# A change to a kernel

A Trainium2 kernel in raw Bass. Each change is traced through the code before it is run; then its result is given, and at the end why.

## The inputs

From the reference program:

~~~python
D_MODEL = 1024
BATCH = 1
SEQ = 512
DEPTH = 2
HEAD_DIM_ATTN = 64
N_HEADS_SB = 8
N_HEADS_DIL = 8
WIDTH_SB = N_HEADS_SB * HEAD_DIM_ATTN
WIDTH_DIL = N_HEADS_DIL * HEAD_DIM_ATTN
ATTN_WIDTH = WIDTH_SB + WIDTH_DIL
DIL_CONFIGS = ((128, 1), (512, 4), (2048, 16))
Q_BLOCK = 128
NUM_BUCKETS = 32
MAX_DISTANCE = 2048
N_HEADS_MLSTM = 8
HEAD_DIM_MLSTM = D_MODEL // N_HEADS_MLSTM
MLSTM_WIDTH = N_HEADS_MLSTM * HEAD_DIM_MLSTM
MLSTM_CHUNK = 128
CONV_WIDTH = 4
FORGET_BIAS_LO = 3.0
FORGET_BIAS_HI = 6.0
D_FF = 2816
N_EVEN = (DEPTH + 1) // 2
N_ODD = DEPTH // 2
EPS = 1e-6
RMS_EPS = 1e-6
LN_EPS = 1e-5
MIX_WIDTH = D_MODEL
POOL_WIDTH = MIX_WIDTH // 2
POOL_WINDOWS = (2, 4, 8, 16)
POOL_GROUPS = len(POOL_WINDOWS)
POOL_GROUP_DIM = POOL_WIDTH // POOL_GROUPS
SSM_WIDTH = MIX_WIDTH - POOL_WIDTH
SSM_GROUP_DIM = 16
SSM_GROUPS = SSM_WIDTH // SSM_GROUP_DIM
SSM_STATE = 64
DT_MIN = 0.001
DT_MAX = 0.1
CONV_CHANNELS = D_MODEL
CONV_KERNEL = 31
N_EVEN_2 = (DEPTH + 1) // 2
def setup_inputs(seed=0):
    out = dict(first_inputs(seed))
    for name, value in second_inputs(seed + 1).items():
        if name != "x":
            out[name + "_2"] = value
    return out
def setup_inputs(seed=0):
    import zlib
    import numpy as np
    out = dict(_drawn_inputs(seed))
    spreads = {}
    factors = {'mlstm_head_g': 21.919,
     'even_norm_2': 3.741,
     'pool_scale_2': 7.115,
     'ssm_log_dt_2': 41.688,
     'ssm_a_re_2': 64.0,
     'ssm_a_im_2': 37.752,
     'ssm_b_re_2': 55.376,
     'ssm_b_im_2': 50.432,
     'ssm_c_re_2': 54.648,
     'ssm_c_im_2': 51.72,
     'odd_norm_2': 4.361,
     'conv_b_2': 22.722,
     'conv_ln_g_2': 18.569,
     'conv_ln_b_2': 51.012}
    for name, (base, spread) in spreads.items():
        noise = np.random.default_rng([zlib.crc32(name.encode()), seed]).standard_normal(out[name].shape)
        drawn = base * np.exp(spread * noise) if base else spread * noise
        out[name] = jnp.asarray(drawn.astype(out[name].dtype))
    for name, factor in factors.items():
        out[name] = (out[name] * factor).astype(out[name].dtype)
    return out
~~~

## The kernel

This version passes the check below. Parts that the changes do not touch are left out, as marked.

~~~python
from contextlib import ExitStack
import numpy as np
import concourse.bass as bass
from concourse import mybir
F32 = mybir.dt.float32
F32R = mybir.dt.float32r
ALU = mybir.AluOpType
ACT = mybir.ActivationFunctionType
AX = mybir.AxisListType
P = 128
T = 512
D = 1024
KD = D // P
# ... lines 14 to 17 left out
RING = 4
SLOT = KD * P
AHEAD = RING - 1
HEADS = 8
EPS_RMS = 1e-6
EPS_LN = 1e-5
# ... lines 24 to 29 stand in the diff
STEP = 4
CH = 2 * 16
NCH = T // STEP
TWO_PI = 6.2831845
ROUND = 12582912.0
NEG = -1e30
# ... lines 36 to 39 left out
for _name, _kinds in (("ffn0", "f"), ("attn", "a"), ("ffn1", "f"), ("ffn2", "f"), ("mlstm", "m"),
                      ("ffn3", "f"), ("even", "e"), ("odd", "o")):
    SECTIONS += {
        "f": [(_name + ".gu", 2 * KF), (_name + ".dn", len(DN) * KD)],
        "a": [("attn.qk", 16), ("attn.v", 8), ("attn.out", 8)],
        "m": [("mlstm.qk", 16), ("mlstm.v", 8), ("mlstm.o", 8), ("mlstm.out", 8)],
        "e": [("even.in", 16), ("even.glu", 4), ("even.out", 8)],
# ... lines 47 to 56 left out
SPLIT = {}
# ... lines 58 to 60 left out
    SPLIT[_name] = _c
# ... lines 62 to 71 left out
EVENT = {"ffn0.pre": 0, "odd.pre": 2 * len(POSTS) + 1, "odd.ln": 2 * len(POSTS) + 2, "final": 2 * len(POSTS) + 3}
# ... lines 73 to 78 left out
VEC = {}
# ... lines 80 to 83 left out
    VEC[_name] = _c
    _c += _n
NVEC = _c
# ... lines 87 to 101 left out
def build(nc, x_in, weights, vecs, consts, rel_bias, buckets, w_gates, pool_w, bst, cst, scratch, turn, park, out):
    ctx = ExitStack()
    with ctx:
# ... lines 105 to 111 left out
        X, XH, XL, HF, MIX = 0, 4096, 8192, 12288, 16384
        RAW = MIX + 24576
        WH = RAW + RING * SLOT
# ... lines 115 to 118 left out
        xh = chunks(place("xh", XH, 4096, F32R)[:, :])
        xl = chunks(place("xl", XL, 4096, F32R)[:, :])
        xs = place("xs", XH, 8192)
        xh_f = xh.bitcast(F32)
# ... lines 123 to 129 left out
        wh = chunks(place("wh", WH, RING * SLOT, F32R)[:, :], SLOT)
        wl = chunks(place("wl", RAW, RING * SLOT, F32R)[:, :], SLOT)
# ... lines 132 to 137 left out
        vec = sb("vecs", (NVEC + 7) // 8 * 8)[:, 0:NVEC]
# ... lines 139 to 152 left out
        negones = sb("negones", P)
        eps = sb("eps", 8)
        inv_d = sb("inv_d", 8)[:, 0:1]
# ... lines 156 to 158 left out
        def unused():
            spare_next[0] += 1
            return spare_cols[:, spare_next[0] - 1:spare_next[0]]
        x_sq, root, rate_post, rate_pre, both = (cols[:, 4 * j:4 * j + 4] for j in range(5))
        gauge = chunks(xs[:, :])
        gauge_mix = chunks(region0(0, 16 * T))
        gauge0 = chunks(region0(0, 8 * T))
# ... lines 166 to 187 left out
        lin = [banks[:, i, :] for i in range(4)]
        ps_n = banks[:, 7, :]
        w_loaded = [sem(f"w_loaded{i}") for i in range(RING)]
        x_loaded = [sem(f"x_loaded{i}") for i in range(KD)]
# ... lines 192 to 203 left out
        x_squared = sem("x_squared")
        fresh_ready = sem("fresh_ready")
        blocks_done = sem("blocks_done")
        tiles_freed = sem("tiles_freed")
        gate_act = sem("gate_act")
        in_loaded = sem("in_loaded")
        consts_loaded = sem("consts_loaded")
# ... lines 211 to 223 left out
        xn_ready = sem("xn_ready")
        x_high = sem("x_high")
        scaled = sem("scaled")
        x_ready = sem("x_ready")
# ... lines 228 to 258 left out
        w_hi = sem("w_hi")
        w_split = sem("w_split")
        t_ready = sem("t_ready")
        hi_ready = sem("hi_ready")
# ... lines 263 to 323 left out
        o_n = sem("o_n")
        o_s = sem("o_s")
        o_sum = sem("o_sum")
        o_total = sem("o_total")
        o_pair = sem("o_pair")
# ... lines 329 to 334 stand in the diff
        def high_part(act, name, s, k=0):
            if isinstance(k, int) and BLK[name] + k + s + AHEAD >= BLOCKS:
                return
            slot = (s + AHEAD) % RING
            act.wait_ge(w_loaded[slot], 16 * (BLK[name] // RING + (s + AHEAD) // RING + 1) + 4 * k)
            act.activation(wh[:, slot, :], raw[:, slot, :], ACT.Copy).then_inc(w_hi, 1)
        def low_part(pool, name, s, k=0):
            if isinstance(k, int) and BLK[name] + k + s + AHEAD >= BLOCKS:
                return
            slot = (s + AHEAD) % RING
            pool.wait_ge(w_hi, BLK[name] + s + AHEAD + 1 + k)
            pool.tensor_tensor(wl[:, slot, :], raw[:, slot, :], wh_f[:, slot, :],
                               ALU.subtract).then_inc(w_split, 1)
        def first_high(act, b):
            act.wait_ge(w_loaded[b], 16)
            act.activation(wh[:, b, :], raw[:, b, :], ACT.Copy).then_inc(w_hi, 1)
        def first_low(eng, b):
            eng.wait_ge(w_hi, b + 1)
            eng.tensor_tensor(wl[:, b, :], raw[:, b, :], wh_f[:, b, :], ALU.subtract).then_inc(w_split, 1)
        def low_parts(pool, name, begun=False):
            if begun:
                for s in range(1, 4):
                    low_part(pool, name, s)
            with pool.Fori(1 if begun else 0, NBLK[name] // 4) as i:
                for s in range(4):
                    low_part(pool, name, s, 4 * i)
        def split_high(act, key, section=None, chunks_=range(KD)):
            for c in chunks_:
                act.wait_ge(t_ready, TNO[key] + c + 1)
                act.activation(xh[:, c, :], hf[:, c, :], ACT.Copy).then_inc(hi_ready, 1)
                if c == 4 and section:
# ... lines 366 to 372 stand in the diff
                if c == 4 and section:
                    low_part(pool, section, 0)
        DT, XR, PHI, R_, EM, SER, MASK, E1, SI, S2, CO, NR, NI, KRE, KIM, DEN, TA, TB = range(0, 288, 16)
        NMX, LSUM, RL = 288, 296, 304
        def col(c, n=16):
# ... lines 378 to 383 left out
        def strip_tensor(pe):
            pe.wait_ge(prep, 1)
            pe.wait_ge(strip_line, 32)
            for half in range(2):
                last = pe.matmul(banks[0:HEADS, 4 + half, 0:320], rb[0:LB, :],
                                 bk[0:LB, 320 * half:320 * half + 320], start=True, stop=True)
            last.then_inc(prep_pe, 1)
        def strip_scalar(act):
            act.wait_ge(prep_pe, 1)
            act.activation(lines[0:HEADS, :].rearrange("p (a n) -> p a n", a=2),
                           banks[0:HEADS, 4:6, 0:320], ACT.Copy).then_inc(prep_act, 1)
# ... lines 395 to 403 left out
        def rates_scalar(act):
            act.activation(col(DT), vec[:, VEC["log_dt"]:VEC["log_dt"] + 16], ACT.Exp).then_inc(prep_exp, 1)
            act.wait_ge(prep, PHASES_MADE)
            act.activation(col(E1), col(XR), ACT.Exp).then_inc(prep_exp, 1)
            act.activation(col(SI), col(PHI), ACT.Sin, scale=TWO_PI).then_inc(prep_exp, 1)
            act.activation(col(S2), col(PHI), ACT.Sin, scale=TWO_PI / 2).then_inc(prep_exp, 1)
# ... lines 410 to 415 left out
        def prep_vector(dve):
# ... lines 417 to 420 left out
            dve.memset(negones[:, :], -1.0).then_inc(tiles_freed, FREE0)
            dve.memset(unused(), 0.0).then_inc(h_lo, 2)
            dve.memset(unused(), 0.0).then_inc(h_mul, 2)
        def credits_vector(dve):
            dve.memset(unused(), 0.0).then_inc(conv_act, 2)
        def halve_vector(dve):
            for c in (8, 40, 56, 88):
                dve.tensor_scalar(vec[:, c:c + 8], vec[:, c:c + 8], 0.5, None, ALU.mult).then_inc(halved, 1)
# ... lines 429 to 470 left out
        def evac(eng, name, n, fn):
            with eng.Fori(0, n // 4) as i:
                for m in range(4):
                    high_part(eng, name, m, 4 * i)
                    eng.wait_ge(blocks_done, BLK[name] + m + 1 + 4 * i)
# ... lines 476 to 503 left out
        def values_out(act, half):
            act.wait_ge(blocks_done, BLK["attn.v"] + 4 * half + 4)
            act.wait_ge(tiles_freed, FREE0 + TILE["attn.v"] + 4 * half)
            for t in range(4):
                act.activation((va, vd)[half][:, t, :], banks[:, 4 + t, :], ACT.Copy,
                               scale=rate_pre[:, t:t + 1]).then_inc(tiles_freed, 1)
        def attention_in_scalar(act):
            for c in range(16):
                if c:
                    high_part(act, "attn.qk", c % 4, c - c % 4)
                if c == 4:
                    act.wait_ge(mask_loaded, 16)
                    act.wait_ge(xn_ready, SPLIT["attn"] + 8)
                    act.activation(ident_r, ident, ACT.Copy).then_inc(mask_turned, 1)
# ... lines 518 to 1172 left out
        def piece_vector(dve, i):
# ... lines 1174 to 1182 left out
            if kind == 0:
# ... lines 1184 to 1189 left out
                dve.scalar_tensor_tensor(two, one, 0.25, two, ALU.add, ALU.subtract).then_inc(piece_made, 1)
# ... lines 1191 to 1196 left out
            part = slice(4 * CH * b, 4 * CH * (b + 1))
# ... lines 1198 to 1220 left out
        def piece_scalar(act, i):
            one, two = piece_pair(i)
            act.wait_ge(piece_made, i + 1)
            if i < 4:
                act.activation(one, one, ACT.Sin, scale=TWO_PI)
                act.activation(two, two, ACT.Sin, scale=TWO_PI).then_inc(piece_sin, 1)
# ... lines 1227 to 1233 left out
        def tables_back(sp):
            for slot in range(3):
                sp.wait_ge(piece_out[slot], 64)
            for q, dst in enumerate((sin_f, cos_f)):
                parked_piece(sp, 0, q, dst, tables_in)
        def lag_b_back(sp):
            sp.wait_ge(xn_ready, SPLIT["even"] + KD)
            for q in range(2):
                parked_piece(sp, 1, q, lag_bf[q], lag_b_in)
        def lag_c_back(sp):
            sp.wait_ge(s_in, 4)
            for q in range(2):
                parked_piece(sp, 2, q, lag_f[q], lag_c_in)
        def even_in_tensor(pe, first_three):
            name = "even.in"
            def dense(m):
                pe.wait_ge(w_split, BLK[name] + m + 1)
                if m >= 4:
                    pe.wait_ge(tiles_freed, FREE0 + TILE[name] + m - 3)
# ... lines 1253 to 1324 left out
        def even_tensor(pe):
            for g in range(4):
                pe.wait_ge(e_pool, g + 1)
                pe.wait_ge(y_taken, 4)
                if g >= 2:
                    pe.wait_ge(t_ready, TNO["even.y"] + g - 1)
                pe.matmul(banks[:, 4 + g % 2, :], pw[:, P * g:P * (g + 1)], r_pool[g], start=True,
                          stop=True).then_inc(e_pm, 1)
            pe.wait_ge(tiles_freed, FREE0 + TILE["even.glu"])
# ... lines 1334 to 1340 stand in the diff
                        pe.matmul(lin[2 * b + vg], wl[:, b, tile], y_hi[:, k, :], start=False, stop=False)
            for b in range(2):
                for k in range(4):
                    pe.wait_ge(xn_ready, SPLIT["glu"] + k + 1)
                    for vg in range(2):
                        tile = slice(P * (4 * vg + k), P * (4 * vg + k + 1))
                        last = pe.matmul(lin[2 * b + vg], wh[:, b, tile], y_lo[:, k, :], start=False, stop=(k == 3))
                last.then_inc(blocks_done, 1)
            for b in range(2, 4):
                pe.wait_ge(w_split, BLK["even.glu"] + b + 1)
                pe.wait_ge(tiles_freed, FREE0 + TILE["even.glu"] + 2 * b - 2)
# ... lines 1352 to 1355 left out
                last.then_inc(blocks_done, 1)
        def even_scalar(act):
            for m in range(16):
                if m:
                    high_part(act, "even.in", m % 4, m - m % 4)
                act.wait_ge(blocks_done, BLK["even.in"] + m + 1)
                if m < 4:
                    act.activation(uin[:, m, :].rearrange("p (s c) -> p c s", s=STEP),
                                   lin[m].rearrange("p (c s) -> p c s", s=STEP), ACT.Copy).then_inc(tiles_freed, 1)
                elif m < 8:
                    act.activation(uin[:, m, :], lin[m % 4], ACT.Copy).then_inc(tiles_freed, 1)
                else:
                    act.activation(zin[:, m - 8, :], lin[m % 4], ACT.Silu).then_inc(tiles_freed, 1)
                if m in (4, 5):
                    for g in range(4 * m - 16, 4 * m - 12):
                        half, q, r = g // 4, g // 2 % 2, g % 2
                        act.wait_ge(b_turned, g + 1)
                        act.activation(lag_f[q][:, T * (2 * half + r):T * (2 * half + r + 1)],
                                       banks[:, 4 + 2 * q + r, :], ACT.Copy).then_inc(b_taken, 1)
                if m == 11:
                    for g in range(4):
                        act.wait_ge(k_made, g + 1)
                        act.activation(toep_f[0:CH, T * g:T * (g + 1)], banks[0:CH, 4 + g, :],
                                       ACT.Copy).then_inc(k_taken, 1)
# ... lines 1380 to 1383 left out
                if m == 12:
                    for b in range(4):
                        act.wait_ge(y_made, b + 1)
                        act.activation(ut_f[:, T * b:T * (b + 1)], banks[:, 4 + b, :], ACT.Copy).then_inc(y_taken, 1)
# ... lines 1388 to 1391 left out
            for c in range(4):
                act.wait_ge(t_ready, TNO["glu"] + c + 1)
                act.activation(y_hi[:, c, :], uin[:, c, :], ACT.Copy).then_inc(hi_ready, 1)
            for b in range(4):
                high_part(act, "even.glu", b)
                if b >= 2:
                    act.wait_ge(tiles_freed, FREE0 + TILE["even.glu"] + 2 * b - 2)
                act.wait_ge(blocks_done, BLK["even.glu"] + b + 1)
# ... lines 1400 to 1404 left out
        def squares_between(act, n, section):
            act.activation(unused(), inv_d, ACT.Sqrt)
            for c in range(KD + 1):
                if c:
                    act.wait_ge(tiles_freed, FREE0 + TILE[section] + c)
                    act.activation(hf[:, c - 1, :], x[:, c - 1, :], ACT.Square).then_inc(x_squared, 1)
                if c < KD:
                    high_part(act, section, c % 4, c - c % 4)
        def residual(dve, name, nxt):
            for c in range(KD + 1):
                if c < KD:
                    dve.wait_ge(blocks_done, BLK[name] + c + 1)
# ... lines 1417 to 1419 left out
        def add_square(dve, name, c):
            dve.wait_ge(x_squared, 8 * {"ffn0.pre": 0, "odd.pre": 1, "final": 2}[name] + c + 1)
# ... lines 1422 to 1426 left out
        def even_vector(dve):
# ... lines 1428 to 1430 left out
            for b in range(4):
# ... lines 1432 to 1448 left out
                tt(bi, bi, q2, ALU.subtract).then_inc(s_step, 1)
# ... lines 1450 to 1462 left out
                tt(state[0][:, cols], br, q1, ALU.subtract).then_inc(s_step, 1)
# ... lines 1464 to 1467 left out
            dve.wait_ge(tiles_freed, FREE0 + TILE["even.in"] + 8)
            for g, w in enumerate((2, 4, 8, 16)):
# ... lines 1470 to 1482 left out
                tt(u_g[:, 0:16], src[:, 0:16], u_g[:, 0:16], ALU.subtract).then_inc(e_pool, 1)
# ... lines 1484 to 1493 left out
            for b in range(4):
# ... lines 1495 to 1498 left out
                dve.wait_ge(tiles_freed, FREE0 + TILE["even.glu"] + 2 * b + 2)
                tt(hf[:, 4 + b, :], hf[:, 4 + b, :], zin[:, 4 + b, :], ALU.mult).then_inc(t_ready, 1)
            residual(dve, "even.out", "odd.pre")
# ... lines 1502 to 1506 left out
        def even_pool(pool):
            for s in range(1, 4):
                low_part(pool, "even.in", s)
            pool.memset(toep_f, 0.0)
            pool.tensor_copy(by_tile(dec_f), gain[:, DECAY:DECAY + NSTATE_T].unsqueeze(2)
                             .to_broadcast([P, NSTATE_T, NCH])).then_inc(decay_set, 1)
            pool.wait_ge(decay_set, 1)
            pool.memset(by_tile(dec_f)[:, :, 0:1], 0.0).then_inc(decay_set, 1)
            with pool.Fori(1, 4) as i:
# ... lines 1516 to 1522 stand in the diff
                if s == 0:
                    split_low(pool, "even.y", chunks_=range(4))
            split_low(pool, "even.y", chunks_=range(4, KD))
            low_parts(pool, "even.out")
        def turn_u(sp):
            for b in range(4):
                sp.wait_ge(tiles_freed, FREE0 + TILE["even.in"] + b + 1)
                sp.dma_start(turn[0, P * b:P * (b + 1), :], uin[:, b, :]).then_inc(u_out, 16)
            sp.wait_ge(u_out, 64)
            for s in range(STEP):
                sp.dma_start(by_tile(ut_f)[CH * s:CH * (s + 1), :, :],
# ... lines 1534 to 1558 left out
        def park_chunk(sp, c):
            sp.wait_ge(g_mul, c + 1)
            sp.dma_start(parked(c), gpad[:, c, 0:WIDE]).then_inc(g_parked, 16)
        def shifted(sp, c):
            sp.wait_ge(g_parked, 16 * (c + 1))
            if c >= 2:
                sp.wait_ge(pe_taps, c - 1)
# ... lines 1566 to 1569 left out
        def odd_in_tensor(pe, first_three):
# ... lines 1571 to 1583 left out
            for b in range(3, len(ODD)):
# ... lines 1585 to 1587 left out
                pe.wait_ge(w_split, BLK["odd.in"] + b + 1)
                if b >= 4:
                    pe.wait_ge(tiles_freed, FREE0 + TILE["odd.in"] + b - 3)
# ... lines 1591 to 1594 left out
        def odd_tensor(pe):
            event = EVENT["odd.ln"]
            for c in range(0, KD, 2):
                pe.wait_ge(o_pair, c // 2 + 1)
                mm = col_sum(pe, wide_sums[1], gpad[:, c, 0:T], c == 0, c == KD - 2)
            mm.then_inc(cols_summed, 1)
            spread_rate(pe, event, rate_post, 7)
        def odd_scalar(act):
            act.wait_ge(o_v, 1)
            def tap_products(c):
# ... lines 1605 to 1607 left out
                for j in range(TAPS_POOL):
                    tap = CONV_K - TAPS_POOL + j
                    act.activation(taps[c % 2][j], gpad[:, c, tap:tap + T], ACT.Copy,
                                   scale=conv_weight(c, tap)).then_inc(tap_prod, 1)
            def keep_pe_sum(c):
# ... lines 1613 to 1616 left out
                act.activation(pe_sum[c % 2], banks[:, 6 + c % 2, :], ACT.Identity,
                               bias=vec[:, bias:bias + 1]).then_inc(pe_kept, 1)
            for b, (kind, c) in enumerate(ODD):
# ... lines 1620 to 1628 left out
                if b == len(ODD) - 1:
                    for other in range(KD):
                        act.wait_ge(o_cen, other + 1)
                        act.activation(gpad[:, other, 0:T], cc[:, other, :], ACT.Square).then_inc(squares, 1)
                act.wait_ge(blocks_done, BLK["odd.in"] + b + 1)
# ... lines 1634 to 1640 left out
            act.activation(root, sums[1], ACT.Sqrt, bias=eps[:, 1:2]).then_inc(root_ready, 1)
            act.activation(unused(), inv_d, ACT.Silu)
            for c in range(KD + 1):
                if c < KD:
                    act.wait_ge(o_n, c + 1)
                    b = VEC["ln_b"] + c
                    act.activation(cc[:, c, :], cc[:, c, :], ACT.Silu, bias=vec[:, b:b + 1]).then_inc(o_s, 1)
                if c:
                    act.wait_ge(t_ready, TNO["odd.y"] + c)
                    act.activation(xh[:, c - 1, :], hf[:, c - 1, :], ACT.Copy).then_inc(hi_ready, 1)
            squares_between(act, 1, "odd.out")
        def odd_vector(dve):
# ... lines 1653 to 1687 left out
            event = EVENT["odd.ln"]
            rate_vector(dve, event, rate_post)
            dve.wait_ge(spread, event + 1)
            for c in range(KD + 1):
                if c < KD:
                    b = VEC["ln_g"] + c
                    dve.wait_ge(squares, c + 1)
                    stt(cc[:, c, :], cc[:, c, :], vec[:, b:b + 1], banks[:, 7, :], ALU.mult, ALU.mult).then_inc(o_n, 1)
# ... lines 1696 to 1704 left out
        def col_sum(pe, dst, chunk, first, last):
            for s in range(4):
                mm = pe.matmul(dst[:, P * s:P * (s + 1)], chunk[:, P * s:P * (s + 1)], inv_d.to_broadcast([P, P]),
# ... lines 1708 to 1713 left out
        def spread_rate(pe, event, rate, bank):
            pe.wait_ge(rate_ready, event + 1)
            spread_columns(pe, banks[:, bank, :], rate).then_inc(spread, 1)
        def branch_tensor(pe, name):
            p = POSTS.index(name)
            buf = gauge if name.startswith("ffn") else gauge_mix
            event = EVENT[name + ".post"]
# ... lines 1721 to 1729 left out
            pe.wait_ge(tiles_freed, FREE0 + TILE[name + (".dn" if name.startswith("ffn") else ".out")] + KD)
            col_sum(pe, wide_sums[2], buf[:, SP[1], :], False, True).then_inc(cols_summed, 1)
        def square_tensor(pe, name):
            event = EVENT[name]
            whole = name == "ffn0.pre"
            pe.wait_ge(acc_ready, ADDED[name] + (7 if whole else 6))
            mm = col_sum(pe, wide_sums[0], acc, True, whole)
            if not whole:
                pe.wait_ge(x_squared, 16 if name == "odd.pre" else 24)
                mm = col_sum(pe, wide_sums[0], hf[:, KD - 1, :], False, True)
            mm.then_inc(cols_summed, 1)
        def root_scalar(act, event, src):
            act.activation(root, src, ACT.Sqrt, bias=eps[:, 0:1]).then_inc(root_ready, 1)
        def rate_vector(dve, event, rate):
            dve.wait_ge(root_ready, event + 1)
            dve.reciprocal(rate, root).then_inc(rate_ready, 1)
        def product3(pe, dst, q, t, in_hi, in_lo, first, last):
            cols = slice(t * P, (t + 1) * P)
            pe.matmul(dst, wh[:, q, cols], in_hi, start=first, stop=False)
            pe.matmul(dst, wl[:, q, cols], in_hi, start=False, stop=False)
            return pe.matmul(dst, wh[:, q, cols], in_lo, start=False, stop=last)
        def block_mm(pe, dst, q, hi, lo, n=KD, k0=0, total=KD):
            for k in range(n):
                last = product3(pe, dst, q, k, hi[:, k0 + k, :], lo[:, k0 + k, :], k0 + k == 0,
                                k0 + k == total - 1)
            last.then_inc(blocks_done, 1)
# ... lines 1756 to 1762 stand in the diff
            for c in range(KD):
# ... lines 1764 to 1771 stand in the diff
                        for s in range(RING):
                            sp.wait_ge(blocks_done, 4 * i + s - 3)
                            load(i, s)
            def some(blocks):
                for b in blocks:
                    sp.wait_ge(blocks_done, b - 3)
                    load(b // RING, b % RING)
            first = BLK["even.in"]
            loads(RING, first + 4)
            tables_back(sp)
            some((first + 4,))
            lag_b_back(sp)
            some(range(first + 5, first + 9))
            turn_u(sp)
            some(range(first + 9, first + 14))
            lag_c_back(sp)
# ... lines 1788 to 1796 left out
            for c in range(KD):
                sp.wait_ge(t_ready, TNO["final"] + c + 1)
                sp.dma_start(out[:, c, :], hf[:, c, :]).then_inc(out_done, 16)
            sp.wait_ge(out_done, 16 * KD)
        @block.tensor
        def _(pe):
            def three_high(name, k, first):
                tile = slice(k * P, (k + 1) * P)
                for s in range(3):
                    if first:
                        pe.wait_ge(w_split, BLK[name] + s + 1)
                    pe.matmul(lin[s], wh[:, s, tile], xh[:, k, :], start=first, stop=False)
                    pe.matmul(lin[s], wl[:, s, tile], xh[:, k, :], start=False, stop=False)
            def three_low(k):
                tile = slice(k * P, (k + 1) * P)
                for s in range(3):
                    pe.matmul(lin[s], wh[:, s, tile], xl[:, k, :], start=False, stop=False)
            def three_last(ks):
                for s in range(3):
                    for k in ks:
                        last = product3(pe, lin[s], s, k, xh[:, k, :], xl[:, k, :], False, k == ks[-1])
                    last.then_inc(blocks_done, 1)
            def two_begun(name, key):
                pe.wait_ge(tiles_freed, FREE0 + TILE["even.glu"] + 6)
# ... lines 1821 to 1827 stand in the diff
            def third_joins(name):
                pe.wait_ge(w_split, BLK[name] + 3)
                for k in range(4):
                    product3(pe, lin[2], 2, k, xh[:, k, :], xl[:, k, :], k == 0, False)
            def first_three(name, key):
                begun = 4 if key == "even.y" else 0
                if begun:
                    two_begun(name, key)
                pe.wait_ge(tiles_freed, FREE0 + TILE[name])
                if begun:
                    third_joins(name)
                for k in range(begun, KD):
# ... lines 1840 to 1846 stand in the diff
                        pe.wait_ge(xn_ready, SPLIT[key] + k)
# ... lines 1848 to 1853 stand in the diff
                    three_high("attn.out", chunk, chunk == 0)
                    three_low(chunk)
            def memory_out(chunk):
                pe.wait_ge(m_hh, chunk + 1)
                if chunk < KD - 1:
                    three_high("mlstm.out", chunk, chunk == 0)
# ... lines 1860 to 1864 left out
            def linear(name, key=None, amid=None, begun=False):
                if key:
                    first_three(name, key)
                    if amid:
                        amid(pe)
                if key or begun:
                    pe.wait_ge(w_split, BLK[name] + 4)
                    block_mm(pe, lin[3], 3, xh, xl)
                with pe.Fori(1 if key or begun else 0, NBLK[name] // 4) as i:
                    for s in range(4):
                        pe.wait_ge(w_split, BLK[name] + s + 1 + 4 * i)
                        pe.wait_ge(tiles_freed, FREE0 + TILE[name] + 4 * i + s - 3)
                        block_mm(pe, lin[s], s, xh, xl)
            def token_major(name, half, dst, freed):
                for b in range(4):
                    pe.wait_ge(w_split, BLK[name] + 4 * half + b + 1)
                    for kk in range(2):
                        k = 2 * b + kk
                        cols = slice(kk * T, (kk + 1) * T)
                        for t in range(4):
                            if k == 0:
                                pe.wait_ge(tiles_freed, FREE0 + TILE[name] + freed[t])
                            tok = slice(t * P, (t + 1) * P)
                            pe.matmul(dst[t], xh[:, k, tok], wh[:, b, cols], start=(k == 0), stop=False)
                            pe.matmul(dst[t], xh[:, k, tok], wl[:, b, cols], start=False, stop=False)
                            last = pe.matmul(dst[t], xl[:, k, tok], wh[:, b, cols], start=False,
                                             stop=(k == 7))
                    last.then_inc(blocks_done, 1)
            high_banks = [banks[:, 4 + t, :] for t in range(4)]
            def attention_values(half):
                token_major("attn.v", half, high_banks, [-12] * 4 if half == 0 else [1, 2, 3, 4])
# ... lines 1896 to 1906 stand in the diff
                with pe.Fori(1, KF // 2) as i:
                    for s in range(4):
                        pe.wait_ge(w_split, BLK[gu] + s + 1 + 4 * i)
                        if s % 2 == 0:
                            pe.wait_ge(tiles_freed, FREE0 + TILE[gu] + 4 * i + s - 2)
                        block_mm(pe, lin[s], s, xh, xl)
                pe.wait_ge(h_lo, 2 + KF * idx + DN[0] + DN[1])
                with pe.Fori(0, 2) as i:
                    for m in range(4):
                        pe.wait_ge(tiles_freed, FREE0 + TILE[dn_] + 4 * i + m - 3)
                        k0 = 0
                        for j, n in enumerate(DN):
                            pe.wait_ge(w_split, BLK[dn_] + 3 * m + j + 1 + 12 * i)
                            if j == 2 and m == 0:
                                pe.wait_ge(h_lo, 2 + KF * (idx + 1))
# ... lines 1922 to 1924 left out
            ffn("ffn0", 0)
            linear("attn.qk", "attn", lambda pe: spread_rate(pe, EVENT["attn.pre"], rate_pre, 6))
            attention_tensor(pe, attention_values, attention_out)
            pe.wait_ge(tiles_freed, FREE0 + TILE["attn.out"])
# ... lines 1929 to 1940 left out
            for b in range(8):
                pe.wait_ge(w_split, BLK["mlstm.o"] + b + 1)
                pe.wait_ge(tiles_freed, FREE0 + TILE["mlstm.o"] + (b - 3 if b > 2 else -4))
                block_mm(pe, lin[b % 4], b % 4, xh, xl)
                if b == 0:
                    pe.wait_ge(tiles_freed, FREE0 + TILE["mlstm.o"])
# ... lines 1947 to 1965 left out
        def _(act):
            def branch_out(name):
                p = POSTS.index(name)
                per = NBLK[name + ".dn" if name.startswith("ffn") else name + ".out"] // KD
                section = name + (".dn" if per > 1 else ".out")
# ... lines 1971 to 1974 left out
                for m in range(KD):
                    last = m == KD - 1
                    for j in range(per):
                        b = per * m + j
                        high_part(act, section, b % 4, b - b % 4)
                    act.wait_ge(blocks_done, BLK[section] + per * (m + 1))
                    if m >= 2:
                        act.wait_ge(acc_ready, ADDED[name] + 3 * max(1, m - 2))
                    g = g_of(name + ".post", m)
                    act.activation(buf[:, S0[m % 2], :], lin[m % 4], ACT.Square).then_inc(branch_sq, 1)
                    act.activation(buf[:, SG[m % 2], :], lin[m % 4], ACT.Square, scale=g).then_inc(branch_sq, 1)
                    if last:
                        act.wait_ge(cols_summed, EVENT[name + ".post"] + 1)
                        root_scalar(act, EVENT[name + ".post"], sums[0])
                    act.activation(hf[:, m, :], lin[m % 4], ACT.Copy, scale=g).then_inc(branch_sq, 1)
                    if name == "ffn3":
                        for i in PIECES[m - 1] if m else PIECES_AHEAD:
                            piece_scalar(act, i)
                        if m == 3:
                            act.activation(unused(), inv_d, ACT.Sqrt)
# ... lines 1995 to 2021 stand in the diff
                    act.wait_ge(gate_scaled, KF * idx + 2 * i + s + 1)
                    act.activation(sg[:, s, :], sg[:, s, :], ACT.Silu).then_inc(gate_act, 1)
                def hidden_high(i, s):
# ... lines 2025 to 2032 stand in the diff
                    high_part(act, gu, 2)
                    strip_scalar(act)
                silu(0, 0)
                if idx:
                    high_part(act, gu, 1)
                hidden_high(0, 0)
                if idx:
                    high_part(act, gu, 2)
                silu(0, 1)
                high_part(act, gu, 3)
                hidden_high(0, 1)
                with act.Fori(1, KF // 2) as i:
                    for s in range(2):
                        high_part(act, gu, 2 * s, 4 * i)
                        silu(i, s)
                        high_part(act, gu, 2 * s + 1, 4 * i)
                        hidden_high(i, s)
                if idx == 0:
                    strip_copies(act)
                    rates_scalar(act)
# ... lines 2053 to 2064 stand in the diff
            attention_scalar(act)
            branch_out("attn")
            split_x("ffn1")
            ffn("ffn1", 1)
            split_x("ffn2")
            ffn("ffn2", 2)
            split_x("mlstm")
            mlstm_scalar(act)
            branch_out("mlstm")
            split_x("ffn3")
# ... lines 2075 to 2079 left out
            act.wait_ge(cols_summed, EVENT["odd.pre"] + 1)
            root_scalar(act, EVENT["odd.pre"], sums[0])
# ... lines 2082 to 2086 left out
        def _(dve):
# ... lines 2088 to 2093 left out
            def post(name):
# ... lines 2095 to 2097 left out
                section = name + (".dn" if ffn_ else ".out")
                buf = gauge if ffn_ else gauge_mix
                nxt = FOLLOWS[name]
                event = EVENT[name + ".post"]
                for m in range(KD):
# ... lines 2103 to 2109 left out
                    if 1 <= m < KD - 1:
                        dve.wait_ge(tiles_freed, FREE0 + TILE[section] + m + 1)
# ... lines 2112 to 2126 left out
                def move(c):
                    if c >= 2:
                        dve.wait_ge(x_ready, scale_x + c - 1)
                    dve.tensor_tensor(term(c), hf[:, c, :], banks[:, 7, :], ALU.mult).then_inc(scaled, 1)
                def add(c):
                    dve.wait_ge(scaled, moved_ + c + 1)
                    dve.tensor_tensor(x[:, c, :], x[:, c, :], term(c), ALU.add).then_inc(x_ready, 1)
                def norm(c):
                    dve.wait_ge(x_ready, scale_x + c + 1)
                    dve.scalar_tensor_tensor(hf[:, c, :], x[:, c, :], g_of(nxt + ".pre", c), banks[:, 6, :],
                                             ALU.mult, ALU.mult).then_inc(t_ready, 1)
                def next_stat():
                    dve.wait_ge(rate_ready, event + 1)
                    dve.wait_ge(cols_summed, event + 2)
# ... lines 2141 to 2144 left out
                    dve.tensor_scalar(x_sq, x_sq, 0.0, None, ALU.max).then_inc(fresh_ready, 1)
                dve.wait_ge(spread, event + 1)
                dve.wait_ge(tiles_freed, FREE0 + TILE[section] + KD)
# ... lines 2148 to 2158 left out
                else:
# ... lines 2160 to 2165 left out
                    dve.wait_ge(spread, event + 2)
# ... lines 2167 to 2174 left out
            def ffn(name, idx):
                gu = name + ".gu"
                event = EVENT[name + ".pre"]
                if idx == 0:
# ... lines 2179 to 2181 left out
                    dve.tensor_copy(x_sq, sums[0]).then_inc(fresh_ready, 1)
                    rate_vector(dve, 0, rate_pre)
                    credits_vector(dve)
                dve.wait_ge(spread, event + 1)
                link(dve, dve.tensor_copy(rstd[:, :], banks[:, 6, :]))
                with dve.Fori(0, KF // 2) as i:
                    for s in range(2):
                        n = 2 * i + (KF * idx + s)
                        dve.wait_ge(blocks_done, BLK[gu] + 4 * i + 2 * s + 1)
                        dve.wait_ge(h_mul, n + 1)
                        dve.tensor_tensor(sg[:, s, :], lin[2 * s], rstd[:, :], ALU.mult).then_inc(gate_scaled, 1)
                        dve.wait_ge(blocks_done, BLK[gu] + 4 * i + 2 * s + 2)
# ... lines 2194 to 2196 left out
                        dve.wait_ge(tiles_freed, FREE0 + TILE[gu] + 4 * i + 2 * s + 2)
                        dve.tensor_tensor(ht[:, s, :], ht[:, s, :], sg[:, s, :], ALU.mult).then_inc(h_mul, 1)
                if idx == 0:
                    halve_vector(dve)
                    rates_vector(dve)
                    dve.wait_ge(halved, 4)
                if idx == 2:
                    gains_vector(dve)
                if idx == 3:
                    for i in PIECES_AHEAD:
# ... lines 2207 to 2216 stand in the diff
            post("attn")
            ffn("ffn1", 1)
            ffn("ffn2", 2)
            mlstm_vector(dve)
            post("mlstm")
            ffn("ffn3", 3)
            even_vector(dve)
            whole("odd.pre", 1)
# ... lines 2225 to 2227 left out
        def _(pool):
            def ffn(name, idx):
                gu = name + ".gu"
                def hidden_low(i, s):
                    pool.wait_ge(h_hi, KF * idx + 2 * i + s + 1)
                    pool.sem_inc(pool_turn, 1)
                    pool.tensor_tensor(at(hl, 2 * i + s), ht[:, s, :], at(hh_f, 2 * i + s),
# ... lines 2235 to 2241 stand in the diff
                low_part(pool, gu, 3)
                hidden_low(0, 1)
                with pool.Fori(1, KF // 2) as i:
                    for s in range(2):
                        low_part(pool, gu, 2 * s, 4 * i)
                        low_part(pool, gu, 2 * s + 1, 4 * i)
                        hidden_low(i, s)
                low_parts(pool, name + ".dn")
            ffn("ffn0", 0)
            pool.wait_ge(blocks_done, BLK["attn.qk"])
            pool.wait_ge(strip_out, 16)
            pool.dma_start(strip, skewed(scratch)).then_inc(strip_in, 16)
            split_low(pool, "attn", "attn.qk")
# ... lines 2255 to 2258 left out
            split_low(pool, "mlstm", "mlstm.qk")
# ... lines 2260 to 2266 left out
            pool.wait_ge(xn_ready, SPLIT["odd"] + KD)
            def gated(b, c):
                pool.wait_ge(tiles_freed, FREE0 + TILE["odd.in"] + b + 1)
# ... lines 2270 to 2342 left out
def kernel(**inputs):
# ... lines 2344 to 2393 left out
    vecs = np.zeros((P, NVEC), np.float32)
# ... lines 2395 to 2431 left out
~~~

## The check

Each version is built for the chip and then run in the instruction-level simulator with its race detector on. The run must end, and the outputs must be finite and agree with the reference within bounds. A version can fail by a data race, a semaphore race, a deadlock, NaN or inf, wrong values, a read of memory that it has not written, or a refusal by the build. The simulator fills memory that was never written with NaN and refuses most reads of bytes that still belong to an earlier tile.

## Change 1, to the kernel above

~~~diff
--- before.py
+++ after.py
@@ -24,6 +24,7 @@
 CONV_K = 31
 PAD = CONV_K - 1
 TAPS_PE, TAPS_DVE, TAPS_POOL = 8, 19, 4
+IDLE_PRODUCTS = 10
 ROWS_TAP = 32
 MCONV_K = 4
 NSTATE_T = 16
@@ -329,6 +330,7 @@
         o_v = sem("o_v")
         prep_exp = sem("prep_exp")
         FREE0 = 4
+        NORMS = VEC["even_norm"]
         def g_of(name, c):
             col = GCOL[name] + c
             return vec[:, col:col + 1]
@@ -366,7 +368,7 @@
                     high_part(act, section, 0)
         def split_low(pool, key, section=None, chunks_=range(KD)):
             for c in chunks_:
-                pool.wait_ge(hi_ready, SPLIT[key] + c + 1)
+                pool.wait_ge(hi_ready, SPLIT[key] - KD + c + 1)
                 if c == 3 and key in DEFERRED[1:]:
                     pool.wait_ge(cols_summed, EVENT[key + ".pre"] + 1)
                 pool.tensor_tensor(xl[:, c, :], hf[:, c, :], xh_f[:, c, :], ALU.subtract).then_inc(xn_ready, 1)
@@ -1334,7 +1336,7 @@
             for b in range(2):
                 pe.wait_ge(w_split, BLK["even.glu"] + b + 1)
                 for k in range(4):
-                    pe.wait_ge(hi_ready, SPLIT["glu"] + k + 1)
+                    pe.wait_ge(hi_ready, SPLIT["glu"] - KD + k + 1)
                     for vg in range(2):
                         tile = slice(P * (4 * vg + k), P * (4 * vg + k + 1))
                         pe.matmul(lin[2 * b + vg], wh[:, b, tile], y_hi[:, k, :], start=(k == 0), stop=False)
@@ -1516,7 +1518,7 @@
                 for s in range(4):
                     low_part(pool, "even.in", s, 4 * i)
             for c in range(4):
-                pool.wait_ge(hi_ready, SPLIT["glu"] + c + 1)
+                pool.wait_ge(hi_ready, SPLIT["glu"] - KD + c + 1)
                 pool.tensor_tensor(y_lo[:, c, :], uin[:, c, :], y_hi_f[:, c, :], ALU.subtract).then_inc(xn_ready, 1)
             for s in range(4):
                 low_part(pool, "even.glu", s)
@@ -1756,7 +1758,7 @@
         block = ctx.enter_context(nc.Block())
         @block.sync
         def _(sp):
-            sp.dma_start(vec[:, :], vecs).then_inc(in_loaded, 16)
+            sp.dma_start(vec[:, 0:NORMS], vecs[:, 0:NORMS]).then_inc(in_loaded, 16)
             def load(i, s):
                 sp.dma_start(raw[:, s, :], weights[bass.ds(4 * i + s, 1)].rearrange("b p n -> (b p) n")
                              ).then_inc(w_loaded[s], 16)
@@ -1764,8 +1766,9 @@
                 sp.dma_start(x[:, c, :], x_in[:, c, :]).then_inc(x_loaded[c], 16)
                 if c < 3:
                     load(0, c)
+            load(0, 3)
             sp.dma_start(cst_sb[:, :], consts[:, 0:NCONST]).then_inc(consts_loaded, 16)
-            load(0, 3)
+            sp.dma_start(vec[:, NORMS:NVEC], vecs[:, NORMS:NVEC]).then_inc(consts_loaded, 16)
             def loads(lo, hi):
                 if hi // RING > lo // RING:
                     with sp.Fori(lo // RING, hi // RING) as i:
@@ -1821,7 +1824,7 @@
                 for s in range(2):
                     pe.wait_ge(w_split, BLK[name] + s + 1)
                 for k in range(4):
-                    pe.wait_ge(hi_ready, SPLIT[key] + k + 1)
+                    pe.wait_ge(hi_ready, SPLIT[key] - KD + k + 1)
                     pe.wait_ge(xn_ready, SPLIT[key] + k + 1)
                     for s in range(2):
                         product3(pe, lin[s], s, k, xh[:, k, :], xl[:, k, :], k == 0, False)
@@ -1840,7 +1843,7 @@
                     if key in DEFERRED:
                         pe.wait_ge(x_high, X_HIGH[key] + k + 1)
                     else:
-                        pe.wait_ge(hi_ready, SPLIT[key] + k + 1)
+                        pe.wait_ge(hi_ready, SPLIT[key] - KD + k + 1)
                     if k < KD - 1:
                         three_high(name, k, k == 0)
                     if k > begun:
@@ -1848,6 +1851,62 @@
                         three_low(k - 1)
                 pe.wait_ge(xn_ready, SPLIT[key] + KD)
                 three_last((KD - 1,))
+            def opening():
+                name = "ffn0.gu"
+                begun = set()
+                def part(s, k, w, v, stop=False):
+                    mm = pe.matmul(lin[s], w[:, s, k * P:(k + 1) * P], v[:, k, :], start=s not in begun, stop=stop)
+                    begun.add(s)
+                    return mm
+                for i in range(IDLE_PRODUCTS):
+                    pe.matmul(ps_n[:, 0:P], negones[:, :], negones[:, :], start=True, stop=True)
+                strip_tensor(pe)
+                pe.wait_ge(w_hi, 1)
+                pe.wait_ge(x_high, 1)
+                part(0, 0, wh, xh)
+                pe.wait_ge(xn_ready, 1)
+                part(0, 0, wh, xl)
+                pe.wait_ge(x_high, 2)
+                part(0, 1, wh, xh)
+                pe.wait_ge(w_split, 1)
+                part(0, 0, wl, xh)
+                part(0, 1, wl, xh)
+                pe.wait_ge(xn_ready, 2)
+                part(0, 1, wh, xl)
+                pe.wait_ge(w_hi, 2)
+                for k in range(2):
+                    part(1, k, wh, xh)
+                    part(1, k, wh, xl)
+                pe.wait_ge(x_high, 3)
+                part(0, 2, wh, xh)
+                part(0, 2, wl, xh)
+                pe.wait_ge(w_split, 2)
+                part(1, 0, wl, xh)
+                part(1, 1, wl, xh)
+                part(1, 2, wh, xh)
+                part(1, 2, wl, xh)
+                pe.wait_ge(xn_ready, 3)
+                part(0, 2, wh, xl)
+                part(1, 2, wh, xl)
+                pe.wait_ge(w_hi, 3)
+                for k in range(3):
+                    part(2, k, wh, xh)
+                    part(2, k, wh, xl)
+                pe.wait_ge(w_split, 3)
+                for k in range(3):
+                    part(2, k, wl, xh)
+                for s in range(3):
+                    for k in range(3, KD):
+                        if s == 0:
+                            pe.wait_ge(x_high, k + 1)
+                        elif s == 2 and k == 5:
+                            square_tensor(pe, "ffn0.pre")
+                        part(s, k, wh, xh)
+                        part(s, k, wl, xh)
+                        if s == 0:
+                            pe.wait_ge(xn_ready, k + 1)
+                        last = part(s, k, wh, xl, stop=k == KD - 1)
+                    last.then_inc(blocks_done, 1)
             def attention_out(chunks):
                 for chunk in chunks:
                     pe.wait_ge(a_oev if chunk < 4 else a_oev2, chunk % 4 + 1)
@@ -1896,11 +1955,10 @@
             def ffn(name, idx):
                 gu, dn_ = name + ".gu", name + ".dn"
                 if idx == 0:
-                    strip_tensor(pe)
-                first_three(gu, name)
-                if idx == 0:
-                    pe.wait_ge(consts_loaded, 16)
-                    square_tensor(pe, "ffn0.pre")
+                    opening()
+                    pe.wait_ge(consts_loaded, 32)
+                else:
+                    first_three(gu, name)
                 spread_rate(pe, EVENT[name + ".pre"], rate_pre, 6)
                 pe.wait_ge(w_split, BLK[gu] + 4)
                 block_mm(pe, lin[3], 3, xh, xl)
@@ -1995,27 +2053,32 @@
                 if FOLLOWS[name] not in DEFERRED:
                     act.wait_ge(fresh_ready, p + 2)
                     root_scalar(act, EVENT[name + ".post"] + 1, x_sq)
+            def opening():
+                for c in range(KD):
+                    act.wait_ge(x_loaded[c], 16)
+                    if c == 0:
+                        act.wait_ge(in_loaded, 16)
+                    act.activation(xh[:, c, :], x[:, c, :], ACT.Copy, scale=g_of("ffn0.pre", c)).then_inc(x_high, 1)
+                    if c < 3:
+                        first_high(act, c)
+                for c in range(KD):
+                    act.activation(gauge0[:, c, :], x[:, c, :], ACT.Square).then_inc(x_squared, 1)
+                    if c == 3:
+                        high_part(act, "ffn0.gu", 0)
+                act.activation(unused(), inv_d, ACT.Sqrt)
             def split_x(name):
                 event = EVENT[name + ".pre"]
                 for c in range(KD):
-                    if event and c == KD - 1:
+                    if c == KD - 1:
                         act.wait_ge(cols_summed, event + 1)
-                    if name == "ffn0":
-                        act.wait_ge(x_loaded[c], 16)
-                        if c == 0:
-                            act.wait_ge(in_loaded, 16)
-                    else:
-                        act.wait_ge(x_ready, 8 * (event // 2 - 1) + c + 1)
+                    act.wait_ge(x_ready, 8 * (event // 2 - 1) + c + 1)
                     g = g_of(name + ".pre", c)
                     act.activation(xh[:, c, :], x[:, c, :], ACT.Copy, scale=g).then_inc(x_high, 1)
                     act.activation(hf[:, c, :], x[:, c, :], ACT.Copy, scale=g).then_inc(hi_ready, 1)
-                    if name == "ffn0" and c < 3:
-                        first_high(act, c)
                     if c == 4:
                         high_part(act, name + (".gu" if name.startswith("ffn") else ".qk"), 0)
-                        if event:
-                            act.wait_ge(fresh_ready, event // 2 + 1)
-                            root_scalar(act, event, x_sq)
+                        act.wait_ge(fresh_ready, event // 2 + 1)
+                        root_scalar(act, event, x_sq)
             def ffn(name, idx):
                 gu = name + ".gu"
                 def silu(i, s):
@@ -2025,8 +2088,6 @@
                     act.wait_ge(h_mul, KF * idx + 2 * i + s + 3)
                     act.activation(at(hh, 2 * i + s), ht[:, s, :], ACT.Copy).then_inc(h_hi, 1)
                 if idx == 0:
-                    for c in range(KD):
-                        act.activation(gauge0[:, c, :], x[:, c, :], ACT.Square).then_inc(x_squared, 1)
                     act.wait_ge(fresh_ready, 1)
                     root_scalar(act, 0, x_sq)
                     high_part(act, gu, 1)
@@ -2053,12 +2114,12 @@
                 branch_out(name)
             act.dma_start(bk[0:LB, :], buckets).then_inc(strip_line, 16)
             act.dma_start(rb[0:NB_BUCKETS, :], rel_bias).then_inc(strip_line, 16)
+            act.wait_ge(tiles_freed, FREE0)
+            act.activation(unused(), inv_d, ACT.Copy)
+            opening()
             act.dma_start(wg[:, :], w_gates).then_inc(gates_loaded, 16)
             act.dma_start(pw[:, :], pool_w).then_inc(gates_loaded, 16)
             act.dma_start(gain[:, 0:P], consts[:, NCONST:NCONST + P]).then_inc(mask_loaded, 16)
-            act.wait_ge(tiles_freed, FREE0)
-            act.activation(unused(), inv_d, ACT.Copy)
-            split_x("ffn0")
             ffn("ffn0", 0)
             split_x("attn")
             attention_in_scalar(act)
@@ -2207,10 +2268,14 @@
                         piece_vector(dve, i)
                 post(name)
             prep_vector(dve)
-            for b in range(3):
-                first_low(dve, b)
             dve.wait_ge(in_loaded, 16)
-            dve.wait_ge(consts_loaded, 16)
+            for c in range(KD):
+                dve.wait_ge(x_high, c + 1)
+                dve.scalar_tensor_tensor(xl[:, c, :], x[:, c, :], g_of("ffn0.pre", c), xh_f[:, c, :], ALU.mult,
+                                         ALU.subtract).then_inc(xn_ready, 1)
+                if c < 3:
+                    first_low(dve, c)
+            dve.wait_ge(consts_loaded, 32)
             ffn("ffn0", 0)
             attention_in_vector(dve)
             attention_vector(dve)
@@ -2235,7 +2300,9 @@
                                        ALU.subtract).then_inc(h_lo, 1)
                 if idx == 0:
                     pool.wait_ge(w_split, 3)
-                split_low(pool, name, section=gu)
+                    low_part(pool, gu, 0)
+                else:
+                    split_low(pool, name, section=gu)
                 low_part(pool, gu, 1)
                 hidden_low(0, 0)
                 low_part(pool, gu, 2)
~~~

### Trace

1. The hunks in order.
- Constants: `IDLE_PRODUCTS = 10`, `NORMS = VEC["even_norm"]`.
- `split_low`, `even_tensor`, `even_pool`, `two_begun`, `first_three`: every printed wait on `hi_ready` drops by KD = 8.
- Sync: `vecs` is split at NORMS. The first part raises `in_loaded`, the second raises `consts_loaded`. `load(0, 3)` moves ahead of both consts transfers.
- PE: new `opening()` uses lin[0..2], `ps_n` (bank 7), `negones`, `strip_tensor` and `square_tensor`. It replaces `first_three` for ffn0.
- ACT: new `opening()` writes xh and gauge0 and makes the first high parts. `split_x` loses its ffn0 cases, and three DMAs move later.
- DVE: makes ffn0's xl itself, interleaved with `first_low`. Its consts wait becomes 32.
- Pool: ffn0 calls only `low_part(pool, gu, 0)` in place of `split_low`.

2. Counts on `hi_ready`. Before, `split_x("ffn0")` wrote hf and added 8. ACT's `opening()` writes no hf and adds none, so every later total is 8 lower. A wait at `SPLIT[key] - KD + c + 1` with SPLIT["attn"] = 8 gives 1 for c = 0 and 8 for c = 7, which matches the increments of `split_x("attn")`. The printed waits on it are all lowered; left-out lines cannot be counted.

3. Counts on `xn_ready` and `x_high`. ACT's `opening()` raises `x_high` 8 times and DVE raises `xn_ready` 8 times, so their totals stay. Could Pool's attn increments mix with DVE's ffn0 ones? Pool's attn split waits for `hi_ready`, raised after ACT has passed `x_ready` for the ffn0 result. That result depends on PE products over all of xl. The producers are ordered.

4. Weight splits. ACT issues xh0, high 0, xh1, high 1, xh2, high 2, then after gauge0 chunk 3 `high_part("ffn0.gu", 0)`: slot (0+3)%4 = 3, waiting for 16 on `w_loaded[3]`, `w_hi` to 4. DVE issues xl0, low 0, xl1, low 1, xl2, low 2. Pool waits `w_split` 3, then `w_hi` 4, then makes low 3. The two producers of `w_split` stay ordered.

5. Possible deadlock. PE's last new wait is `square_tensor` at s = 2, k = 5, needing `acc_ready` 7. DVE needs `x_high` 8 and `consts_loaded` 32 before `ffn("ffn0", 0)`; ACT's `opening()` waits for loads only, and sync issues its opening DMAs without waiting for PE. Blocks 0 and 1 have released their counts by then. No cycle appears in the printed lines.

6. Split `vec`. Does a reader reach a column at or above NORMS early? `g_of("ffn0.pre", c)` is read by ACT and DVE after `in_loaded` 16; the GCOL layout is left out. ACT's `rates_scalar` reads `log_dt` after `fresh_ready` 1, which DVE raises after `consts_loaded` 32. The skill's DMA page warns that two DMAs sharing a semaphore make an intermediate count meaningless; both printed waits use the full 32. This closes for the printed users.

7. Accumulation in `opening()`. For lin[0] the first `part(0, 0, wh, xh)` has start=True because 0 is not in `begun`; `begun.add` makes the rest start=False. The other first uses are (1,0,wh,xh) and (2,0,wh,xh). Terms for s = 0: k = 0 has wh·xh, wh·xl, wl·xh; k = 1 and 2 also get three; k = 3..7 get three in the loop, stop at k = 7. The same 24 products come out for s = 1 and s = 2. `blocks_done` ends at 3. The waits `x_high` 1–3, `xn_ready` 1–3, `w_hi` 1–3 and `w_split` 1–3 stand before each operand's first read. `square_tensor` between products of lin[2] writes `wide_sums[0]`, whose bank is left out; lin is banks 0..3.

8. The removed waits. For ffn0, `first_three` began with `pe.wait_ge(tiles_freed, FREE0 + TILE[name])`, which also implied that DVE had finished the memset that raises FREE0. The lin banks have no earlier user at kernel start, so their products do not need it. `inv_d` in `square_tensor` is reached through `x_squared` and ACT's `tiles_freed` wait. That leaves the idle products.

9. The idle products: `for i in range(IDLE_PRODUCTS): pe.matmul(ps_n[:, 0:P], negones[:, :], negones[:, :], start=True, stop=True)`. Who writes `negones` first? The printed writer is DVE: `dve.memset(negones[:, :], -1.0).then_inc(tiles_freed, FREE0)`. It is in `prep_vector`, in the same block. Does PE wait on `tiles_freed`, or on anything, before trip 0? In `opening()` nothing precedes the loop. In PE's `ffn`, `if idx == 0: opening()` comes first, and `ffn("ffn0", 0)` is the first printed call in PE's block; the printed lines ahead of it are helper definitions. The first wait on PE is `pe.wait_ge(prep, 1)` inside `strip_tensor`, issued after all ten products.

10. Could other machinery order them? The skill's architecture page says that the engines have their own instruction streams and synchronise only through semaphores. The memset increments `tiles_freed`, but the idle products do not wait for it. Trip 0, trip 5 and trip 9 alike read all 128 columns of `negones` with `tiles_freed` possibly 0. Later waits cannot order an earlier read. DVE's memset stands behind left-out lines 417–420, so PE may also read NaN fill. The result lands in bank 7 and a later start=True product may overwrite it, so the outputs themselves need not be harmed. The pair of accesses stays unordered on any schedule.

11. Remaining places. Moving the wg, pw and gain DMAs behind `opening()` only delays their signals. DVE's `scalar_tensor_tensor` has SBUF operands and a [P, 1] scalar, all legal. gauge0 squares still precede the `x_squared` counts that `add_square` takes.

12. Weighing. The one fault found is PE's read of `negones` with nothing to order it after DVE's memset. It can be reported as an unordered read and write, or as a read of unwritten bytes if that check acts at the read. The missing order holds whatever the timing, so the race is forecast first, with the unwritten read as the near alternative. The other hunks balance in the printed lines.

Verdict before the run: it fails with a data race (chance of passing: 7 in 100).

### Result

The version failed with a data race.

~~~text
RaceCondition: Single-core race (core 0)
WRITE(negones_sb_69) without proper synchronization with prior op READ(negones_sb_69) which is PE instruction #9, but this WRITE is only synchronized with PE instructions through #0.
Prior Instruction I-418 :  PE Matmult out=[dt.float32@banks_set+3584:[[4096, 128], [1, 128]]] in=[dt.float32@negones_sb_69_set:[[128, 128], [1, 128]], dt.float32@negones_sb_69_set:[[128, 128], [1, 128]]] start_tensor_calc=True stop_tensor_calc=True tile_size=(128, 128) tile_position=(0, 0) 
Current Instruction I-9271 : DVE Memset out=[dt.float32@negones_sb_69_set:[[128, 128], [1, 128]]] mode=Const constant=3212836864  update:S[tiles_freed]+=4
~~~

## Trying a fix

Steps 9 and 10 found it: PE instruction #9, Matmult I-418, reads negones_sb_69, unordered with DVE Memset I-9271, whose update is tiles_freed += 4. PE must wait for FREE0, that 4, before the idle loop; waiting there guards all ten products and keeps them.

~~~diff
--- before.py
+++ after.py
@@ -1859,4 +1859,5 @@
                     begun.add(s)
                     return mm
+                pe.wait_ge(tiles_freed, FREE0)
                 for i in range(IDLE_PRODUCTS):
                     pe.matmul(ps_n[:, 0:P], negones[:, :], negones[:, :], start=True, stop=True)
~~~

The wait puts every read of negones after the memset. ACT's later increments of tiles_freed in ffn0 follow blocks that PE finishes after this wait, so they are ordered behind it. The risk is a cycle if a left-out line of prep_vector waits for PE, which is unlikely, or a second fault in the early gauge0 writes or the split vec load that the first one hid. A pass is the likelier outcome. Chance of passing: 84 in 100.

The patched version passed the check.

The run confirms that the wait closes the race and that no left-out line of `prep_vector` waits for PE in a cycle; the patched version was not run on a chip. The patch cures the fault and keeps the ten products. They, and `strip_tensor` behind them in PE's stream, now start after the memset. The forecast names "ACT's later increments of tiles_freed in ffn0"; no printed line shows ACT raising it there, so that was a guess at left-out lines.

## Why change 1 failed

The skill's architecture page gives the rule: engines order each other only through semaphores, so an increment orders nothing for an engine that does not wait for it, directly or through a semaphore that another engine raises after such a wait. Before the change, the `tiles_freed` wait of `first_three` stood ahead of PE's ffn0 products, and the printed `strip_tensor` before it does not read `negones`.

On a chip. The products could read stale bytes, but they land in bank 7 as start=True writes. Whether any result survives depends on left-out lines, so harm is unclear and not run.

The trace in hindsight. Steps 9 and 10 decided it: they look for a wait ahead of the first reader and find PE's first one too late. Step 5 passes over one changed wait: after `opening()`, and so after `square_tensor`, PE also takes `pe.wait_ge(consts_loaded, 32)`. It closes no cycle, since sync issues both transfers without waiting for PE.

The result settles step 12's alternative: the checker reported the race at the write, and no unwritten-read error came first. The patched version's pass supports the counts of steps 2 to 7, in the simulator only.

Steps that rested on left-out lines: 2 (SPLIT["attn"]), 4 (BLK["ffn0.gu"]), 5 (ADDED["ffn0.pre"], behind `acc_ready` 7), 6 (the GCOL layout), 7 (the bank of `wide_sums[0]`) and 8 (the writer of `inv_d`). Step 10's remark that the outputs need not be harmed rests on left-out later writes to bank 7.

To carry over. When a change adds dummy or warm-up products at the head of an engine's stream, check that a wait that orders them after the operand's writer, directly or through another engine, stands before the first of them, even if their result is meant to be thrown away.
